# Two-layer trunk: mixer, memory attention, dense FFN, sorted expert mixture

A Trainium2 kernel in Tile, and a series of changes to it. Each change is traced through the code, then its result is given.

The kernel keeps 256 tokens in two fp32 row tiles `h` and runs two layers over them, each a mixer and an attention over a memory, followed by a dense FFN in layer 0 and a mixture of eight experts in layer 1. One `Stream` feeds most of the weights of that pass: raw chunks arrive by DMA from the sync queue into tag "r", and `do_split` makes, of each part not marked full, a rounded hi part on ScalarE and a remainder lo on VectorE, so that three float32r matmuls stand in for one fp32 matmul. `get` splits a few parts ahead of the reader, and `ahead` sets how many raw chunks are loaded in advance. In the expert phase `sort()` ranks experts 1 to 7 by token count into `which`, and every weight load that `dynamic` gives for a place other than 0 takes its expert number from there. Dependencies and pool slots order the engines, and a final pass runs under `tc.If` when an expert holds more rows than its place can take.

## The inputs

The reference program's inputs, by name, type and shape:

~~~text
x: float32 [1, 256, 1024]
mem: float32 [1, 256, 1024]
norm_mix_g: float32 [2, 1024]
w_in: float32 [2, 1024, 2368]
conv_a_w: float32 [2, 31, 384]
conv_a_b: float32 [2, 384]
ln_a_g: float32 [2, 384]
ln_a_b: float32 [2, 384]
conv_b_w: float32 [2, 3, 320]
ln_c_g: float32 [2, 320]
ln_c_b: float32 [2, 320]
gmlp_ws: float32 [2, 5, 128, 128]
gmlp_b: float32 [2, 5, 128]
mix_out_g: float32 [2, 1024]
w_mix_out: float32 [2, 1024, 1024]
norm_x_g: float32 [2, 1024]
norm_mem_g: float32 [2, 1024]
w_xq: float32 [2, 1024, 1024]
w_xkv: float32 [2, 1024, 2048]
w_xo: float32 [2, 1024, 1024]
norm_ffn_g: float32 [2, 1024]
ffn_w_gate: float32 [1, 1024, 2816]
ffn_w_up: float32 [1, 1024, 2816]
ffn_w_down: float32 [1, 2816, 1024]
moe_router: float32 [1, 1024, 8]
moe_w_gate: float32 [1, 8, 1024, 3584]
moe_w_up: float32 [1, 8, 1024, 3584]
moe_w_down: float32 [1, 8, 3584, 1024]
norm_final_g: float32 [1024]
~~~

## The kernel

This version passes the check below. Parts that the changes do not touch are left out, as marked.

~~~python
import contextlib
import numpy as np
import concourse.bass as bass
from concourse import mybir
F32 = mybir.dt.float32
F32R = mybir.dt.float32r
BF16 = mybir.dt.bfloat16
I32 = mybir.dt.int32
AF = mybir.ActivationFunctionType
OP = mybir.AluOpType
AX = mybir.AxisListType
SP_ = mybir.EngineType.SP
P = 128
D = 1024
S = 256
NT = S // P
KC = D // P
AW, BW, CW = 384, 320, 320
AK, BK = 31, 3
HEADS = 4
FF = 2816
NE = 8
FE = 3584
EPS = 1e-6
RSQRT_SEED = 1597463007.0
C_MIX, C_X, C_MEM, C_FFN, C_OUT = 0, 8, 16, 24, 32
C_AW, C_AB, C_BW, C_GB = 40, 133, 136, 145
NCC = 150
KORD = [6, 7, 4, 5, 3, 0, 1, 2]
ORDER = ["L 13 s b k a 4 k 5 k m 8 g 11 r k k 41 k 68 k 30 x t k 183 v1000 v8 33",
         "7 b s a k k k 4 m g 23 k k r k 42 k 86 v 31 t 14 v4 66"]
TAPS = [(3, 4, 1), (3, 4, 2)]
SCALE_A = [1, 1]
ATTEND = ["q0 q1 S0 q2 S1 T0 q3 O0 T1 S2 S3 O1.T2.T3.O2.O3.",
          "q0 q1 S0 q2 T0 S1 q3 T1 O0 S2 S3 O1..T2 T3.O2 O3.."]
FULL = ["1111111110001100", "0110001111101100"]
SPL = [(j * 512, min(512, FF - j * 512)) for j in range((FF + 511) // 512)]
KEPT = 2
R_BUFS = 16
M_BUFS = 8
SPLIT_BUFS = 3
SPLIT_AHEAD = 3
HALF = 64
SMALL = 4
LEAD = 3
NJ = FE // 512
SMALL_BUFS = 24
def trunk(tc, x, xt_in, mem, mt_in, wa, wb, wc, wl0, wk1, wl1, wff, wmoe, cc, tk, moec, ident_d, gfin, out):
    nc = tc.nc
    PE, ACT, DVE, POOL = nc.tensor, nc.scalar, nc.vector, nc.gpsimd
    with contextlib.ExitStack() as c:
        c.enter_context(tc.manual_schedule())
        cp = c.enter_context(tc.tile_pool(name="cp", bufs=1))
        rp = c.enter_context(tc.tile_pool(name="rp", bufs=R_BUFS))
        mp = c.enter_context(tc.tile_pool(name="mp", bufs=M_BUFS))
        hp = c.enter_context(tc.tile_pool(name="hp", bufs=SPLIT_BUFS))
        sp = c.enter_context(tc.tile_pool(name="sp", bufs=SMALL_BUFS))
        pp = c.enter_context(tc.tile_pool(name="pp", bufs=8, space=bass.MemoryType.PSUM))
        n_ = [0]
        def nm(s):
            n_[0] += 1
            return f"{s}{n_[0]}"
        def R(shape, dt=F32, s="r"):
            return rp.tile(shape, dt, name=nm(s), tag="r")
        def M(shape, dt=F32, s="m"):
            return mp.tile(shape, dt, name=nm(s), tag="m")
        def T(shape, dt=F32):
            return sp.tile(shape, dt, name=nm("t"), tag="t")
        def mm(s="mm"):
            return pp.tile([P, 512], F32, name=nm(s), tag="mm")
        h = [cp.tile([P, D], F32, name=f"h{t}") for t in range(NT)]
        ident = cp.tile([P, P], F32, name="ident")
        cct = cp.tile([P, 2 * NCC], F32, name="cct")
        warm = sp.tile([P, 1], F32, name="warm", tag="t")
        nc.gpsimd.memset(warm, 0.0)
        def table(f):
            ACT.activation(warm, warm, f)
        table(AF.Sigmoid)
        xraw = R([P, KC, S], s="xr")
        def load_first():
            nc.sync.dma_start(out=cct, in_=cc)
            for k0, k1 in ((0, 2), (2, 4), (4, 8)):
                nc.sync.dma_start(out=xraw[:, k0:k1], in_=xt_in[:, k0:k1])
        def load_rest():
            nc.sync.dma_start(out=h[0], in_=x[0:P, :])
            nc.sync.dma_start(out=h[1], in_=x[P:S, :])
            nc.sync.dma_start(out=ident, in_=ident_d)
        def col(l, i, n=1):
            return cct[:, l * NCC + i:l * NCC + i + n]
        bg = []
        def pop(n):
            while n and bg:
                q = bg.pop(0)
                q.pop(0)()
                if q:
                    bg.append(q)
                n -= 1
        class Stream:
            def __init__(self, srcs, ahead):
                self.src = srcs
                self.parts = [(i, j, w, f) for i, (_, w, full) in enumerate(srcs) for j, f in enumerate(full)]
                self.ahead = ahead
                self.raw, self.split, self.nd, self.ns, self.i = {}, {}, 0, 0, 0
                self.tiles = {}
                self.wide = False
            def dma(self, upto, then=None):
                while self.nd < min(upto, len(self.src)):
                    a, w, full = self.src[self.nd]
                    n = len(full)
                    r = R([P, n * w], s="w")
                    if callable(a):
# ... lines 112 to 114 left out
                    else:
                        for j in range(n):
                            nc.sync.dma_start(out=r[:, j * w:(j + 1) * w], in_=a[:, j * w:(j + 1) * w])
                            if then and j == 0:
                                then()
                    self.raw[self.nd] = r
                    self.nd += 1
            def do_split(self):
                c, j, w, full = self.parts[self.ns]
                self.dma(c + 1)
                if full:
                    self.split[self.ns] = self.raw[c][:, j * w:(j + 1) * w]
                    self.ns += 1
                    self.dma(c + self.ahead)
                    return
                n = len(self.src[c][2])
                if c not in self.tiles:
                    self.tiles = {c: (hp.tile([P, n * w], F32R, name=nm("hi"), tag="hi"),
                                      hp.tile([P, n * w], F32R, name=nm("lo"), tag="lo"))}
                hi, lo = self.tiles[c]
                m = n - j if self.wide else 1
                ws = slice(j * w, (j + m) * w)
                r = self.raw[c][:, ws]
                ACT.activation(hi[:, ws], r, AF.Copy)
                DVE.tensor_tensor(lo[:, ws], r, hi[:, ws].bitcast(F32), op=OP.subtract)
                for i in range(j, j + m):
                    ws = slice(i * w, (i + 1) * w)
                    self.split[self.ns] = hi[:, ws], lo[:, ws]
                    self.ns += 1
                self.dma(c + self.ahead)
            def get(self, held=0):
                i = self.i
                c0 = self.parts[i - held][0]
                while (self.ns < min(i + 1 + SPLIT_AHEAD, len(self.parts))
                       and self.parts[self.ns][0] < c0 + SPLIT_BUFS):
                    self.do_split()
                self.i += 1
                return self.split.pop(i)
            def many(self, n):
                return [self.get(held=j) for j in range(n)]
        def mm3(ps, ah, al, bh, bl, start, stop):
            PE.matmul(ps, ah, bh, start=start, stop=False)
            PE.matmul(ps, ah, bl, start=False, stop=False)
            PE.matmul(ps, al, bh, start=False, stop=stop)
        def tok(t):
            return slice(t * P, (t + 1) * P)
        def rsqrt(v, n):
# ... lines 162 to 177 left out
        class Rms:
            def __init__(self, src):
                self.src = src
                self.nt = len(src)
                self.ss = T([P, self.nt, 2])
            def sq(self, t, n):
                src = self.src[t][:, n * 512:(n + 1) * 512]
                ACT.activation(M([P, 512], BF16, s="jk"), src, AF.Square, accum_out=self.ss[:, t, n:n + 1])
            def r(self):
                v = T([P, self.nt])
                DVE.tensor_tensor(v, self.ss[:, :, 0], self.ss[:, :, 1], op=OP.add)
                DVE.tensor_scalar(v, v, 1.0 / D, EPS, op0=OP.mult, op1=OP.add)
                return rsqrt(v, self.nt)
            def all(self):
                for t in range(self.nt):
                    for n in range(2):
                        self.sq(t, n)
                return self.r()
        def evict_hl(hi, lo, ps):
            ACT.activation(hi, ps, AF.Copy)
            DVE.tensor_tensor(lo, ps, hi.bitcast(F32), op=OP.subtract)
        def evict_bank(items):
            for hi, lo, ps, g in items:
                ACT.activation(hi, ps, AF.Copy, scale=g)
            for hi, lo, ps, g in items:
                DVE.scalar_tensor_tensor(lo, ps, g, hi.bitcast(F32), op0=OP.mult, op1=OP.subtract)
        class XT:
            def __init__(self, s="xt"):
                self.t = [R([P, 2, 4, S], F32R, s=s) for _ in range(2)]
            def hi(self, k, sl=slice(None)):
                return self.t[k // 4][:, 0, k % 4, sl]
            def lo(self, k, sl=slice(None)):
                return self.t[k // 4][:, 1, k % 4, sl]
        def transpose_in(xt, xs, l, gcol, ks):
            for k0 in range(0, len(ks), 2):
                kk = ks[k0:k0 + 2]
                ps = mm().rearrange("p (k s) -> p k s", k=2)
                for j, k in enumerate(kk):
                    for t in range(NT):
                        PE.transpose(ps[:, j, tok(t)], xs[:, t, k * P:(k + 1) * P], ident)
                evict_bank([(xt.hi(k), xt.lo(k), ps[:, j, :], col(l, gcol + k)) for j, k in enumerate(kk)])
        class Norm:
            def __init__(self, l, gcol, split=True, more=()):
                self.l, self.g, self.split = l, gcol, split
                self.xt = XT() if split else None
                self.xf = None if split else R([P, KC, S], s="xf")
                self.rms = Rms(h + list(more))
            def T(self, t, k0s=(0, 4)):
                for k0 in k0s:
# ... lines 227 to 231 left out
                    if self.split:
                        evict_bank([(self.xt.hi(k, tok(t)), self.xt.lo(k, tok(t)), p_, g) for k, p_, g in src])
                    else:
                        for k, p_, g in src:
                            if k0:
                                ev = lambda k=k, p_=p_, g=g: DVE.tensor_scalar(
                                    self.xf[:, k, tok(t)], p_, g, None, op0=OP.mult)
                                if t:
# ... lines 240 to 244 left out
            def load(self, raw, k0, k1):
                ks = range(k0, k1)
                gs = [col(self.l, self.g + k) for k in ks]
                for k, g in zip(ks, gs):
                    ACT.activation(self.xt.hi(k), raw[:, k, :], AF.Copy, scale=g)
                for k, g in zip(ks, gs):
                    DVE.scalar_tensor_tensor(self.xt.lo(k), raw[:, k, :], g, self.xt.hi(k).bitcast(F32),
                                             op0=OP.mult, op1=OP.subtract)
            def stats(self):
                self.rms.sq(1, 1)
                self.r = self.rms.r()
        def proj_cm(st, xt, ps):
            wh, wl = st.get()
            for k in range(KC):
                w = slice(k * P, (k + 1) * P)
                mm3(ps, wh[:, w], wl[:, w], xt.hi(k), xt.lo(k), k == 0, k == KC - 1)
        def residual(accs, t, n):
            w = slice(n * 512, (n + 1) * 512)
            DVE.tensor_tensor(h[t][:, w], accs[t][n], h[t][:, w], op=OP.add)
        def out_parts(parts, ks, accs, src, first, last, nxt):
            for t in range(NT):
                for n in range(2):
                    w = slice(n * 512, (n + 1) * 512)
                    for i, k in enumerate(ks):
                        a, b = src(k, t)
                        mm3(accs[t][n], a, b, parts[i][0][:, w], parts[i][1][:, w],
                            first and i == 0, last and i == len(ks) - 1)
                    if last:
                        residual(accs, t, n)
                        if t == 1 and n == 0:
                            nxt.T(0)
                        if (t, n) != (1, 1):
                            nxt.rms.sq(t, n)
        def banks():
            return [[mm("acc") for _ in range(2)] for _ in range(NT)]
        def project_out(st, order, src, nxt, hook):
            accs = banks()
            for i, k in enumerate(order[:-3]):
                hook(i)
                out_parts([st.get()], [k], accs, src, i == 0, False, None)
            hook(KC - 3)
            out_parts(st.many(3), order[-3:], accs, src, False, True, nxt)
        mct = cp.tile([P, 256], F32, name="mct")
        rb = mct[:, 0:S]
        class MemRms:
            def load(self):
                self.m = R([P, NT, D], s="mem")
                nc.sync.dma_start(out=self.m, in_=mem.rearrange("(t p) d -> p t d", p=P))
            def rows(self):
                return [self.m[:, t, :] for t in range(NT)]
# ... lines 295 to 300 left out
            def spread(self):
                ps = mm()
                for t in range(NT):
                    PE.matmul(ps[:, tok(t)], self.one, self.d[:, t, :], start=True, stop=True)
                ACT.activation(rb, ps[:, 0:S], AF.Copy)
        mr = MemRms()
        class KV:
# ... lines 308 to 314 left out
            def keep_load(self, c):
                self.raw = R([P, 2, 1024], s="w")
                nc.sync.dma_start(out=self.raw, in_=wl1[c].rearrange("p (j w) -> p j w", j=2))
            def keep_split(self, c):
                hi, lo = R([P, 2, 1024], F32R, s="khi"), R([P, 2, 1024], F32R, s="klo")
                for j in range(2):
                    ACT.activation(hi[:, j], self.raw[:, j], AF.Copy)
                    DVE.tensor_tensor(lo[:, j], self.raw[:, j], hi[:, j].bitcast(F32), op=OP.subtract)
                    self.kept[2 + 2 * c + j] = hi[:, j], lo[:, j]
            def load(self):
                self.mt = R([P, KC, S], s="mt")
                nc.sync.dma_start(out=self.mt, in_=mt_in)
# ... lines 327 to 352 left out
            def split_m(self, halves=(0, 1)):
                if halves[0] == 0:
                    self.ms = XT("ms")
                for i in halves:
# ... lines 357 to 359 left out
                    DVE.tensor_tensor(t[:, 1], src, t[:, 0].bitcast(F32), op=OP.subtract)
            def v_head(self, st, mid=None):
                hd = self.nv
                self.nv += 1
# ... lines 364 to 380 left out
            def kh(self, hd, d, i):
                return self.k[hd // 2][:, i, hd % 2, d, :]
            def vh(self, hd, m, d, i):
                return self.v[hd // 2][:, i, hd % 2, m, d * P:(d + 1) * P]
# ... lines 385 to 399 left out
        def mixer(l, st, kv, norm, start):
# ... lines 401 to 405 left out
            def load_tk():
                nc.sync.dma_start(out=tkt, in_=tk[l])
                nc.gpsimd.memset(wst[64:128, :, 0:64], 0.0)
# ... lines 409 to 417 left out
            def rr(t):
                return norm.r[:, t:t + 1]
# ... lines 420 to 475 left out
            def ln(dst, src, g, b, on_dve):
# ... lines 477 to 493 left out
                def affine(t):
                    DVE.tensor_tensor(dst[t], dst[t], g, op=OP.mult)
                    DVE.tensor_tensor(dst[t], dst[t], b, op=OP.add)
                return stats, affine
            def group_rms(c0, n, on_act):
                ng = n // 64
                ss = T([P, NT * ng])
# ... lines 501 to 547 left out
            def c_gate():
                for t in range(NT):
                    u = y[:, t, AW + BW:]
                    DVE.tensor_tensor(u, cm[t], u, op=OP.mult)
                sq_bc(5, 10)
            yt = XT()
            st_c, af_c = ln(cv, cv, lncg, lncb, 0)
            def affine_c():
                for t in range(NT):
                    af_c(t)
# ... lines 558 to 657 left out
            def osrc(k, t):
                hd, d = k // 2, k % 2
                return tuple(o[hd // 2][:, i, hd % 2, d, tok(t)] for i in range(2))
# ... lines 661 to 668 left out
        later = []
        def pe_later(n=1):
            for _ in range(n):
                if later:
                    later.pop(0)()
        class Step:
            ahead = before = mid = nxt = half = done = None
        def up(st, s, accs, mid=None):
            np_ = s.w // 128
            per = 1024 // s.w
            def part(i, wh, wl, t):
                for j in range(per):
                    k = i * per + j
                    w = slice(j * s.w, (j + 1) * s.w)
                    a, b = s.x(k, t)
                    mm3(accs[t][:, 0:s.w], a, b, wh[:, w], wl[:, w], k == 0, k == KC - 1)
            if mid:
                parts = st.many(np_)
                for t in range(NT):
                    for i in range(np_):
                        part(i, *parts[i], t)
                        if t == 0 and i == np_ // 2 - 1:
                            mid()
            else:
                for i in range(np_):
                    w = st.get()
                    for t in range(NT):
                        part(i, *w, t)
        def act_T(s):
            s.ah, s.al = [], []
            both = R([P, NT, 2, 512], F32R, s="ah")
            for t in range(NT):
# ... lines 701 to 706 left out
                s.al.append(al)
        def down(st, s, hook=None):
            nf = s.w // P
            if s.first:
                s.box["acc"] = banks()
            accs = s.box["acc"]
            def src(f, t):
                fs = slice(f * P, (f + 1) * P)
                return s.ah[t][:, fs], s.al[t][:, fs]
            if s.nxt:
                out_parts(st.many(nf), list(range(nf)), accs, src, False, True, s.nxt)
                return
            for f in range(nf):
                wh, wl = st.get()
                for t in range(NT):
                    for n in range(2):
                        w = slice(n * 512, (n + 1) * 512)
                        mm3(accs[t][n], *src(f, t), wh[:, w], wl[:, w], s.first and f == 0, False)
                if f == nf // 2 - 1 and hook:
                    hook()
# ... lines 727 to 752 left out
            def first_mid():
                norm.T(1)
                table(AF.Silu)
                norm.stats()
# ... lines 757 to 770 left out
        twice = cp.tile([P, HALF], F32, name="twice")
        tri = cp.tile([P, 2, P], BF16, name="tri")
# ... lines 773 to 779 left out
        def route(norm):
# ... lines 781 to 784 left out
            def logits(t, ks):
                for k in ks:
                    PE.matmul(lp[:, t, :], norm.xf[:, k, tok(t)], rt[:, k, :], start=k == 0, stop=k == KC - 1)
# ... lines 788 to 817 left out
            slot = cp.tile([P, NT, NE], F32, name="slot")
            DVE.scalar_tensor_tensor(slot, pos, 1.0, sel, op0=OP.add, op1=OP.mult)
            comb = cp.tile([P, NT, NE], F32, name="comb")
            nmax = cp.tile([P, 1], I32, name="nmax")
            a, dm, ex, w1, w2 = T([P, NT, NE]), T([P, NT, 1]), T([P, NT]), T([P, NT]), T([P, NT])
            slotp = cp.tile([P, NT, NE], F32, name="slotp")
            combp = cp.tile([P, NT, NE], F32, name="combp")
            which = cp.tile([P, NE], I32, name="which")
            bases = cp.tile([P, NE], F32, name="bases")
            no = NE - 1
            sel7 = cp.tile([P, no, no], F32, name="sel7")
            def permute(dst, src):
# ... lines 830 to 833 left out
                DVE.tensor_reduce(dst[:, :, 1:], m, axis=AX.X, op=OP.add)
            def sort():
                n = T([P, NE])
                DVE.tensor_copy(n, cnt)
                mine = n[:, 1:].unsqueeze(2).to_broadcast([P, no, no])
                other = n[:, 1:].unsqueeze(1).to_broadcast([P, no, no])
                a, b = M([P, no, no], s="so"), M([P, no, no], s="so")
                DVE.tensor_tensor(a, mine, other, op=OP.is_gt)
                DVE.tensor_tensor(b, mine, other, op=OP.is_equal)
                DVE.tensor_tensor(b, b, earlier[:, 1:, 1:], op=OP.mult)
                DVE.tensor_tensor(a, a, b, op=OP.add)
                rk = T([P, no])
                DVE.tensor_reduce(rk, a, axis=AX.X, op=OP.add)
                DVE.tensor_scalar(rk, rk, 1.0, None, op0=OP.add)
                ids = iota[:, 0:no]
                DVE.tensor_tensor(sel7, rk.unsqueeze(1).to_broadcast([P, no, no]),
                                  ids.unsqueeze(2).to_broadcast([P, no, no]), op=OP.is_equal)
                DVE.tensor_tensor(a, sel7, ids.unsqueeze(1).to_broadcast([P, no, no]), op=OP.mult)
                wf = T([P, no])
                DVE.tensor_reduce(wf, a, axis=AX.X, op=OP.add)
                DVE.tensor_copy(which[:, 1:], wf)
                permute(slotp, slot)
                DVE.tensor_scalar(bases[:, 1:], rk, SMALL + 0.5, float(P - HALF), op0=OP.is_gt, op1=OP.mult)
                DVE.tensor_scalar(bases[:, 1:], bases[:, 1:], float(HALF), None, op0=OP.add)
                nc.gpsimd.memset(bases[:, 0:1], float(P))
                DVE.tensor_tensor(a[:, 0, :], sel7[:, SMALL - 1, :], n[:, 1:], op=OP.mult)
                mx = T([P, 2])
                DVE.tensor_reduce(mx[:, 0:1], a[:, 0, :], axis=AX.X, op=OP.add)
                DVE.tensor_scalar(mx[:, 0:1], mx[:, 0:1], float(P - HALF), None, op0=OP.add)
                DVE.tensor_reduce(mx[:, 1:2], n, axis=AX.X, op=OP.max)
                DVE.tensor_tensor(mx[:, 0:1], mx[:, 0:1], mx[:, 1:2], op=OP.max)
                DVE.tensor_copy(nmax, mx[:, 0:1])
            def weights():
                POOL.tensor_scalar(one, rank, 0.5, None, op0=OP.is_lt)
                POOL.tensor_tensor(two, sel, one, op=OP.subtract)
                POOL.tensor_tensor(a, two, one, op=OP.subtract)
                POOL.tensor_tensor(a, a, lg, op=OP.mult)
                for w in (4, 2):
                    POOL.tensor_tensor(a[:, :, 0:w], a[:, :, 0:w], a[:, :, w:2 * w], op=OP.add)
                POOL.tensor_tensor(dm, a[:, :, 0:1], a[:, :, 1:2], op=OP.add)
                for t in range(NT):
                    ACT.activation(ex[:, t:t + 1], dm[:, t, :], AF.Exp, scale=r[:, t:t + 1])
                table(AF.Silu)
            def combine():
# ... lines 878 to 884 left out
                permute(combp, comb)
            return (slot, comb, slotp, combp, which, bases, nmax, r, []), weights, sort, combine
        class Final:
            def load(self):
                self.x, self.g = R([P, NT, D], s="fin"), R([P, D], s="gf")
                nc.sync.dma_start(out=self.g, in_=gfin)
                self.rms = Rms(h)
            def r(self):
# ... lines 893 to 901 left out
                return y
            def all(self, part):
                for t, n in ((0, 0), (1, 0), (0, 1), (1, 1)):
                    part(t, n)
                    self.rms.sq(t, n)
                r = self.r()
                for t in range(NT):
                    for n in range(2):
                        w = slice(n * 512, (n + 1) * 512)
                        x = self.x[:, t, w]
                        DVE.scalar_tensor_tensor(x, h[t][:, w], r[:, t:t + 1], self.g[:, w], op0=OP.mult, op1=OP.mult)
                        nc.sync.dma_start(out=out[t * P:(t + 1) * P, w], in_=x)
        class Place:
            def __init__(self, run, i, small):
                self.run, self.i, self.small = run, i, small
                self.n = HALF if small else P
            def gather(self):
                i, n = self.i, self.n
                slot, r, src = self.run.slot, self.run.r, self.run.src
                def one_hot():
                    self.pg = M([P, NT, n], s="pg")
                    self.back_ = M([P, NT, P], s="pb")
                    for t in range(NT):
                        DVE.tensor_scalar(self.pg[:, t, :], iota[:, 0:n], slot[:, t, i:i + 1], r[:, t:t + 1],
                                          op0=OP.is_equal, op1=OP.mult)
                    for t in range(NT):
                        q = P // n
                        DVE.tensor_scalar(self.back_[:, t, :].rearrange("p (q n) -> p q n", q=q),
                                          iota[:, 0:n].unsqueeze(1).to_broadcast([P, q, n]),
                                          slot[:, t, i:i + 1], None, op0=OP.is_equal)
                    self.xg = R([P, KC, 2, n], F32R, s="xg")
                def block(k0):
                    m = 512 // n
                    ps = mm()
                    for j in range(m):
                        kk = slice((k0 + j) * P, (k0 + j + 1) * P)
                        for t in range(NT):
                            PE.matmul(ps[:, j * n:(j + 1) * n], src(t)[:, kk], self.pg[:, t, :],
                                      start=t == 0, stop=t == NT - 1)
                    evict_bank([(self.xg[:, k0 + j, 0], self.xg[:, k0 + j, 1], ps[:, j * n:(j + 1) * n],
                                 col(1, C_FFN + k0 + j)) for j in range(m)])
                def back():
                    ps = mm()
                    for t in range(NT):
                        PE.transpose(ps[:, tok(t)], self.back_[:, t, :], ident)
                    self.scat = M([P, S], F32R, s="sc")
                    ACT.activation(self.scat, ps[:, 0:S], AF.Copy)
                return [one_hot] + [lambda k=k: block(k) for k in range(0, KC, 512 // n)] + [back]
            def prepare(self):
                first, *rest = self.gather()
                first()
                later.extend(rest)
            def half(self, n, acc):
                if not n:
                    self.y = R([P, 2, D], F32R, s="y")
                w = slice(n * 512, (n + 1) * 512)
                evict_hl(self.y[:, 0, w], self.y[:, 1, w], acc)
            def part(self, t, n):
                ps = mm()
                w = slice(n * 512, (n + 1) * 512)
# ... lines 962 to 965 left out
                                         op0=OP.mult, op1=OP.add)
            def done(self):
                later.append(lambda: None)
                for n in range(2):
                    for t in range(NT):
                        later.append(lambda t=t, n=n: self.part(t, n))
        class Block:
            def __init__(self, st, place, j):
                self.st, self.place, self.first, self.last = st, place, j == 0, j == NJ - 1
                self.small = place.small
            def product(self, x, out, items, first, last):
                if self.small:
                    ops = [(x[:, f].rearrange("p i s -> p (i s)"), it[i]) for i in range(2) for f, *it in items]
                else:
                    ops = [(x[:, f, i], w) for f, wh, wl in items for i, w in ((0, wh), (0, wl), (1, wh))]
                for i, (a, w) in enumerate(ops):
                    PE.matmul(out, a, w, start=first and i == 0, stop=last and i == len(ops) - 1)
            def up(self, out):
                for c in range(2):
                    items = []
                    for i, (wh, wl) in enumerate(self.st.many(2)):
                        items += [(4 * c + 2 * i + q, wh[:, q * 512:(q + 1) * 512], wl[:, q * 512:(q + 1) * 512])
                                  for q in range(2)]
                    self.product(self.place.xg, out, items, c == 0, c == 1)
            def copy(self, ps):
                m = M([P, 512], s="gu")
                ACT.activation(m, ps, AF.Copy)
                return m
            def turn(self, m):
                n = self.place.n
                ps = mm()
                for f in range(4):
                    w = m[:, f * P:(f + 1) * P]
                    if self.small:
                        PE.matmul(ps[:, f * n:(f + 1) * n], w, twice, start=True, stop=True)
                    else:
                        PE.transpose(ps[:, f * n:(f + 1) * n], w, ident)
                return ps[:, 0:4 * n]
            def gate(self):
                g = mm()
                self.up(g)
                if self.small:
                    self.g = self.copy(g)
                else:
                    self.a = M([P, 512], s="a")
                    ACT.activation(self.a, g, AF.Silu)
            def value(self):
                u = mm()
                self.up(u)
                if self.small:
                    self.u = self.copy(u)
                else:
                    DVE.tensor_tensor(self.a, u, self.a, op=OP.mult)
            def gated(self):
                if self.small:
                    ps = self.turn(self.g)
                    self.a = M([P, 4 * HALF], s="a")
                    ACT.activation(self.a, ps, AF.Silu)
            def hidden(self):
                n = self.place.n
                if self.small:
                    ps = self.turn(self.u)
                    self.hl = M([P, 4, 2, n], F32R, s="hl")
                    DVE.tensor_tensor(self.a, ps, self.a, op=OP.mult)
                    v = self.a.rearrange("p (f s) -> p f s", f=4)
                else:
                    v = self.turn(self.a).rearrange("p (f s) -> p f s", f=4)
                    self.hl = R([P, 4, 2, n], F32R, s="hl")
                hi, lo = self.hl[:, :, 0], self.hl[:, :, 1]
                ACT.activation(hi, v, AF.Copy)
                DVE.tensor_tensor(lo, v, hi.bitcast(F32), op=OP.subtract)
            def down(self, hook=None, end=None):
                p = self.place
                if self.first:
                    p.acc = [mm("acc") for _ in range(2)]
                for c in range(2):
                    parts = self.st.many(2)
                    for n in range(2):
                        w = slice(n * 512, (n + 1) * 512)
                        items = [(2 * c + i, wh[:, w], wl[:, w]) for i, (wh, wl) in enumerate(parts)]
                        self.product(self.hl, p.acc[n], items, self.first and c == 0, self.last and c == 1)
                        if self.last and c == 1:
                            p.half(n, p.acc[n])
                    if c == 0 and hook:
                        hook()
                if self.last:
                    (end or p.done)()
        class Run:
            def __init__(self, slot, comb, r, saved):
                self.slot, self.comb, self.r, self.saved = slot, comb, r, saved
            def src(self, t):
                return self.saved[0][:, t, :] if self.saved else h[t]
            def save(self):
                self.saved.append(R([P, NT, D], s="hs"))
                for t in range(NT):
                    ACT.activation(self.saved[0][:, t, :], h[t], AF.Copy)
            def blocks(self, st, steps, before):
                fin = Final()
                prev = None
                todo = [Block(st, p, j) for p, j in steps]
                for i, b in enumerate(todo):
                    last = i == len(todo) - 1
                    if i in before:
                        before[i]()
                    if last:
                        fin.load()
                    b.gate()
                    pe_later()
                    if prev:
                        prev.hidden()
                    pe_later()
                    b.value()
                    pe_later()
                    b.gated()
                    if prev:
                        prev.down(b.hidden if last else None)
                    pe_later()
                    prev = b
                while later:
                    pe_later()
                table(AF.Sqrt)
                prev.down(end=lambda: fin.all(prev.place.part))
        def merged():
            large = [(p, j) for p in [0] + list(range(1 + SMALL, NE)) for j in range(NJ)]
            small = [(p, j) for p in range(1, 1 + SMALL) for j in range(NJ)]
            order = large[:LEAD]
            for i in range(max(len(large) - LEAD, len(small))):
                order += small[i:i + 1] + large[LEAD + i:LEAD + i + 1]
            return order
        def chunks(order, at):
            src = []
            for i, (p, j) in enumerate(order):
                src += [at(p, 6 * j + c) for c in range(4)]
                if i:
                    q, k = order[i - 1]
                    src += [at(q, 6 * k + c) for c in (4, 5)]
            q, k = order[-1]
            src += [at(q, 6 * k + c) for c in (4, 5)]
            return [(a, 1024, (False, False)) for a in src]
        where = {}
        def dynamic(p, i):
            if not p:
                return wmoe[0, i]
            def ap():
                if p not in where:
                    where[p] = nc.values_load(where["tile"][0:1, p:p + 1], engines=[SP_], min_val=1, max_val=NE - 1)
                return wmoe[bass.ds(where[p], 1), i].rearrange("o p w -> (o p) w")
            return ap
        def moe(st, routed, weights, sort, combine):
            slot, comb, slotp, combp, which, bases, nmax, r, saved = routed
            where["tile"] = which
            order = merged()
            run = Run(slotp, combp, r, saved)
            places = [Place(run, p, 1 <= p <= SMALL) for p in range(NE)]
            places[0].run = Run(slot, comb, r, saved)
            st.wide = True
            first = places[0].gather()
            later.append(first.pop())
            later.append(combine)
            for i, f in enumerate(first):
                f()
                if i == 0:
                    for _ in range(2):
                        st.do_split()
                    weights()
                    sort()
            st.ahead = R_BUFS - 7
            before = {}
            at = {x: i for i, x in enumerate(order)}
            def add(i, f):
                before.setdefault(i, []).append(f)
            add(LEAD, run.save)
            for p in range(1, NE):
                add(max(1, at[p, 0] - 3), places[p].prepare)
            run.blocks(st, [(places[p], j) for p, j in order],
                       {i: lambda fs=fs: [f() for f in fs] for i, fs in before.items()})
        def moe_rest(routed):
            slot, comb, slotp, combp, which, bases, nmax, r, saved = routed
            here = T([P, NT, NE])
            DVE.tensor_tensor(here, slot, bases.unsqueeze(1).to_broadcast([P, NT, NE]), op=OP.subtract)
            run = Run(here, comb, r, saved)
            places = [Place(run, p, False) for p in range(NE)]
            order = [(p, j) for p in range(NE) for j in range(NJ)]
            st = Stream(chunks(order, lambda p, i: wmoe[p, i]), R_BUFS - 7)
            st.wide = True
            for f in places[0].gather():
                f()
            run.blocks(st, [(places[p], j) for p, j in order],
                       {NJ * p - 1: places[p].prepare for p in range(1, NE)})
        def seq(a, n, w, full=None):
            full = full or (False,) * (n * a.shape[0])
            return [(a[i], w, full[i * n:(i + 1) * n]) for i in range(a.shape[0])]
        def group(l):
            return seq(wa[l], 2, 1024) + seq(wb[l], 2, 3 * BW) + seq(wc[l], 2, 2 * CW)
        def rest(l, a):
            f = tuple(x == "1" for x in FULL[l])
            n = l * KEPT
            f = f[2 * (l + n):14] + (False,) * 8 + f[14:16] + (False,) * 16
            return seq(a[n:], 2, 1024, f)
        one = (FULL[1][0] == "1",), (FULL[1][1] == "1",)
        st = Stream(group(0) + rest(0, wl0) + seq(wff, 2, 1024) + seq(wk1[0:1], 1, 1024, one[0]) + group(1)
                    + seq(wk1[1:2], 1, 1024, one[1]) + rest(1, wl1) + chunks(merged(), dynamic), 3)
        st.dma(2, load_first)
        load_rest()
# ... lines 1170 to 1172 left out
        def start0():
# ... lines 1174 to 1178 left out
            def stats():
                norm.r = norm.rms.all()
            return stats
        norm = mixer(0, st, kv, norm, start0)
        nxt = Norm(0, C_FFN)
        attention(0, st, kv, norm, nxt)
        st.ahead = 4
        kv1 = KV(1)
        norm, nxt = nxt, Norm(1, C_MIX)
        steps = {0: [kv1.load], 1: [kv1.prep], 2: [kv1.split_m]}
        for c in range(KEPT):
            steps.setdefault(c + 1, []).append(lambda c=c: kv1.keep_load(c))
            steps.setdefault(c + 2, []).insert(0, lambda c=c: kv1.keep_split(c))
        dense_ffn(st, norm, nxt, {i: lambda fs=fs: [f() for f in fs] for i, fs in steps.items()})
        st.ahead = 3
        load_moe()
        norm = nxt
        def start1():
            kv1.k_block(st)
            table(AF.Sigmoid)
            norm.T(1)
            norm.stats()
        norm = mixer(1, st, kv1, norm, start1)
        nxt = Norm(1, C_FFN, split=False)
        attention(1, st, kv1, norm, nxt)
        st.ahead = R_BUFS - 2
        routed, *pieces = route(nxt)
        moe(st, routed, *pieces)
        nv = nc.values_load(routed[6][0:1, 0:1], min_val=0, max_val=S)
        with tc.If(nv > P):
            moe_rest(routed)
def _halves(blocks):
    a = np.stack(blocks)
    n = a.shape[0]
    return np.ascontiguousarray(a.reshape(n // 2, 2, P, 1024).transpose(0, 2, 1, 3).reshape(n // 2, P, 2048))
def _cm(w, cols):
    return w[:, cols].reshape(KC, P, P).transpose(1, 0, 2).reshape(P, 1024)
def _groups(a):
# ... lines 1217 to 1221 left out
    out = [ga]
    for c0, n in ((2 * AW, 3 * BW), (2 * AW + 3 * BW, 2 * CW)):
        v = w[:, :, c0:c0 + n]
        out.append(np.ascontiguousarray(
            v.reshape(2, KC // 2, 2, P, n).transpose(0, 1, 3, 2, 4).reshape(2, KC // 2, P, 2 * n)))
    return out
def _dense(l, a):
    def r(o, n):
        return list(range(o, o + n))
# ... lines 1231 to 1244 left out
def _ffn_blocks(wg, wu, wd, spl):
    def up(w, c0, n):
        per = 1024 // n
        b = w[:, c0:c0 + n].reshape(KC // per, per, P, n)
        return [b[i].transpose(1, 0, 2).reshape(P, 1024) for i in range(KC // per)]
    def dn(c0, n):
        return [wd[c0 + f * P:c0 + (f + 1) * P] for f in range(n // P)]
    return [(up(wg, c0, n), up(wu, c0, n), dn(c0, n)) for c0, n in spl]
def _pipeline(steps):
    blocks = []
    prev = None
    for g, u, d in steps:
        blocks += g + u
        if prev is not None:
            blocks += prev
        prev = d
    return blocks + prev
def _layout(a):
    a = {k: np.asarray(v) for k, v in a.items()}
    f = {}
    f["x"] = a["x"][0]
# ... lines 1266 to 1273 left out
    for e in range(NE):
        steps = _ffn_blocks(a["moe_w_gate"][0, e], a["moe_w_up"][0, e], a["moe_w_down"][0, e],
                            [(j * 512, 512) for j in range(NJ)])
        moe.append(_halves([b for s in steps for p in s for b in p]))
    f["wmoe"] = np.stack(moe)
    cc = np.zeros((2, P, NCC), np.float32)
    tk = np.zeros((2, P, 2048), np.float32)
# ... lines 1281 to 1307 left out
_INS = ["x", "x_t", "mem", "mem_t", "wa", "wb", "wc", "wl0", "wk1", "wl1", "wff", "wmoe", "cc", "tk", "moec", "ident", "gfin"]
_OUTS = [((S, D), "float32")]
def kernel(**inputs):
    import concourse.bacc as _bacc
    import concourse.tile as _tile
    from concourse.bass_utils import run_bass_kernel_spmd as _run
    laid = _layout(inputs)
    nc = _bacc.Bacc("TRN2", target_bir_lowering=False, num_devices=1)
    arrays, args = {}, []
    for name in _INS:
        a = np.ascontiguousarray(laid[name])
        arrays[f"in_{name}_dram"] = a
        args.append(nc.dram_tensor(f"in_{name}_dram", a.shape, mybir.dt.from_np(a.dtype), kind="ExternalInput").ap())
    for i, (shape, dtype) in enumerate(_OUTS):
        dt = mybir.dt.from_np(np.dtype(dtype))
        args.append(nc.dram_tensor(f"out_{i}_dram", shape, dt, kind="ExternalOutput").ap())
# ... lines 1324 to 1328 left out
~~~

## The check

Each version is built for the chip and then run in the instruction-level simulator with its race detector on. The run must end, and the outputs must be finite and agree with the reference within bounds. A version can fail by a data race (a PSUM bank conflict among them), a semaphore race, a deadlock, NaN or inf, wrong values, a read of memory that it has not written, or a refusal by the build. The simulator fills memory that was never written with NaN and refuses most reads of bytes that still belong to an earlier tile. Tile gives a tile its slot at its first write; tiles of one tag take their slots in the order in which the code first writes them, while other ready work may be reordered; a deadlock over slots is found when the kernel is built.

## Change 1, to the kernel above

~~~diff
--- before.py
+++ after.py
@@ -36,10 +36,11 @@
 FULL = ["1111111110001100", "0110001111101100"]
 SPL = [(j * 512, min(512, FF - j * 512)) for j in range((FF + 511) // 512)]
 KEPT = 2
-R_BUFS = 16
+R_BUFS = 22
 M_BUFS = 8
-SPLIT_BUFS = 3
-SPLIT_AHEAD = 3
+SPLIT_BUFS, SPLIT_AHEAD = 3, 3
+WIDE_BUFS, WIDE_AHEAD = 5, 8
+WIDE_LOAD = 7
 HALF = 64
 SMALL = 4
 LEAD = 3
@@ -53,7 +54,6 @@
         cp = c.enter_context(tc.tile_pool(name="cp", bufs=1))
         rp = c.enter_context(tc.tile_pool(name="rp", bufs=R_BUFS))
         mp = c.enter_context(tc.tile_pool(name="mp", bufs=M_BUFS))
-        hp = c.enter_context(tc.tile_pool(name="hp", bufs=SPLIT_BUFS))
         sp = c.enter_context(tc.tile_pool(name="sp", bufs=SMALL_BUFS))
         pp = c.enter_context(tc.tile_pool(name="pp", bufs=8, space=bass.MemoryType.PSUM))
         n_ = [0]
@@ -129,8 +129,8 @@
                     return
                 n = len(self.src[c][2])
                 if c not in self.tiles:
-                    self.tiles = {c: (hp.tile([P, n * w], F32R, name=nm("hi"), tag="hi"),
-                                      hp.tile([P, n * w], F32R, name=nm("lo"), tag="lo"))}
+                    self.tiles = {c: (R([P, n * w], F32R, s="hi"),
+                                      R([P, n * w], F32R, s="lo"))}
                 hi, lo = self.tiles[c]
                 m = n - j if self.wide else 1
                 ws = slice(j * w, (j + m) * w)
@@ -145,8 +145,8 @@
             def get(self, held=0):
                 i = self.i
                 c0 = self.parts[i - held][0]
-                while (self.ns < min(i + 1 + SPLIT_AHEAD, len(self.parts))
-                       and self.parts[self.ns][0] < c0 + SPLIT_BUFS):
+                ahead, bufs = (WIDE_AHEAD, WIDE_BUFS) if self.wide else (SPLIT_AHEAD, SPLIT_BUFS)
+                while self.ns < min(i + 1 + ahead, len(self.parts)) and self.parts[self.ns][0] < c0 + bufs:
                     self.do_split()
                 self.i += 1
                 return self.split.pop(i)
@@ -980,8 +980,10 @@
                     ops = [(x[:, f, i], w) for f, wh, wl in items for i, w in ((0, wh), (0, wl), (1, wh))]
                 for i, (a, w) in enumerate(ops):
                     PE.matmul(out, a, w, start=first and i == 0, stop=last and i == len(ops) - 1)
-            def up(self, out):
+            def up(self, out, mid=None):
                 for c in range(2):
+                    if c and mid:
+                        mid()
                     items = []
                     for i, (wh, wl) in enumerate(self.st.many(2)):
                         items += [(4 * c + 2 * i + q, wh[:, q * 512:(q + 1) * 512], wl[:, q * 512:(q + 1) * 512])
@@ -1009,9 +1011,9 @@
                 else:
                     self.a = M([P, 512], s="a")
                     ACT.activation(self.a, g, AF.Silu)
-            def value(self):
+            def value(self, mid=None):
                 u = mm()
-                self.up(u)
+                self.up(u, mid)
                 if self.small:
                     self.u = self.copy(u)
                 else:
@@ -1022,15 +1024,14 @@
                     self.a = M([P, 4 * HALF], s="a")
                     ACT.activation(self.a, ps, AF.Silu)
             def hidden(self):
+                if self.small:
+                    DVE.tensor_tensor(self.a, self.turn(self.u), self.a, op=OP.mult)
+                else:
+                    self.a = self.turn(self.a)
+            def parts(self):
                 n = self.place.n
-                if self.small:
-                    ps = self.turn(self.u)
-                    self.hl = M([P, 4, 2, n], F32R, s="hl")
-                    DVE.tensor_tensor(self.a, ps, self.a, op=OP.mult)
-                    v = self.a.rearrange("p (f s) -> p f s", f=4)
-                else:
-                    v = self.turn(self.a).rearrange("p (f s) -> p f s", f=4)
-                    self.hl = R([P, 4, 2, n], F32R, s="hl")
+                self.hl = (M if self.small else R)([P, 4, 2, n], F32R, s="hl")
+                v = self.a.rearrange("p (f s) -> p f s", f=4)
                 hi, lo = self.hl[:, :, 0], self.hl[:, :, 1]
                 ACT.activation(hi, v, AF.Copy)
                 DVE.tensor_tensor(lo, v, hi.bitcast(F32), op=OP.subtract)
@@ -1074,11 +1075,14 @@
                     if prev:
                         prev.hidden()
                     pe_later()
-                    b.value()
+                    b.value(prev and prev.parts)
                     pe_later()
                     b.gated()
+                    def hidden():
+                        b.hidden()
+                        b.parts()
                     if prev:
-                        prev.down(b.hidden if last else None)
+                        prev.down(hidden if last else None)
                     pe_later()
                     prev = b
                 while later:
@@ -1129,7 +1133,7 @@
                         st.do_split()
                     weights()
                     sort()
-            st.ahead = R_BUFS - 7
+            st.ahead = WIDE_LOAD
             before = {}
             at = {x: i for i, x in enumerate(order)}
             def add(i, f):
@@ -1146,7 +1150,7 @@
             run = Run(here, comb, r, saved)
             places = [Place(run, p, False) for p in range(NE)]
             order = [(p, j) for p in range(NE) for j in range(NJ)]
-            st = Stream(chunks(order, lambda p, i: wmoe[p, i]), R_BUFS - 7)
+            st = Stream(chunks(order, lambda p, i: wmoe[p, i]), WIDE_LOAD)
             st.wide = True
             for f in places[0].gather():
                 f()
@@ -1201,7 +1205,7 @@
         norm = mixer(1, st, kv1, norm, start1)
         nxt = Norm(1, C_FFN, split=False)
         attention(1, st, kv1, norm, nxt)
-        st.ahead = R_BUFS - 2
+        st.ahead = 6 * LEAD - 3
         routed, *pieces = route(nxt)
         moe(st, routed, *pieces)
         nv = nc.values_load(routed[6][0:1, 0:1], min_val=0, max_val=S)
~~~

The change moves the hi and lo split tiles from hp into rp, raises R_BUFS to 22, gives wide streams their own split window and load depth, sets st.ahead before route to 6 * LEAD - 3, and separates parts() from hidden(). Two things are to be checked: whether the tiles live together under tag "r" fit 22 slots, and whether every dynamic weight load is issued after sort() writes which.

Outside the wide phase `get` still splits at most three chunks, so six slots join the 16 that rp had: 22. In the steady wide phase five pairs (10), six raw chunks ahead, three xg, hs, y and one hl make at most 22. A deeper first burst only makes a lookahead split wait while the first gate's matmuls free chunk 0's pair. The slots suffice.

`merged()` opens with `large[:LEAD]`, three blocks of place 0, and `chunks` lists 4 + 6 + 6 = 16 chunks for them, 0 to 15. Chunk 16 is `at(1, 0)`, whose `ap()` loads a register from `where["tile"]`, that is which.

`project_out` ends on `st.many(3)`. Its last get counts from the last-but-one chunk, so the window of three reaches expert chunk 0 only. In moe, with `st.wide` set, the two `st.do_split()` calls take chunks 1 and 2. The second calls `self.dma` with 2 + 15 = 17 and so loads chunk 16. `sort()` and its `DVE.tensor_copy(which[:, 1:], wf)` come after, so the register is loaded from bytes of which that nothing has written.

Verdict: it reads memory that it has not written, or goes out of bounds.

Result: the version read memory that it had not written, or went out of bounds.

~~~text
RuntimeError: Attempt to read data for sbuf tensor which_5674 (id: 594) accessed memory that's uninitialized
~~~

## Change 2, to the kernel above

~~~diff
--- before.py
+++ after.py
@@ -53,7 +53,6 @@
         cp = c.enter_context(tc.tile_pool(name="cp", bufs=1))
         rp = c.enter_context(tc.tile_pool(name="rp", bufs=R_BUFS))
         mp = c.enter_context(tc.tile_pool(name="mp", bufs=M_BUFS))
-        hp = c.enter_context(tc.tile_pool(name="hp", bufs=SPLIT_BUFS))
         sp = c.enter_context(tc.tile_pool(name="sp", bufs=SMALL_BUFS))
         pp = c.enter_context(tc.tile_pool(name="pp", bufs=8, space=bass.MemoryType.PSUM))
         n_ = [0]
@@ -129,8 +128,8 @@
                     return
                 n = len(self.src[c][2])
                 if c not in self.tiles:
-                    self.tiles = {c: (hp.tile([P, n * w], F32R, name=nm("hi"), tag="hi"),
-                                      hp.tile([P, n * w], F32R, name=nm("lo"), tag="lo"))}
+                    self.tiles = {c: (R([P, n * w], F32R, s="hi"),
+                                      R([P, n * w], F32R, s="lo"))}
                 hi, lo = self.tiles[c]
                 m = n - j if self.wide else 1
                 ws = slice(j * w, (j + m) * w)
~~~

The change removes the pool hp and allocates the hi and lo tiles of Stream.do_split from rp under tag "r", with R_BUFS and the load depths left as they are. Two things are to be checked: whether the raw, hi, lo and other tiles live together under tag "r" fit 16 slots, and whether every split tile keeps its slot until the last matmul that reads it.

The last slice of `SPL` is 256 wide, so the dense FFN ends in `out_parts(st.many(nf), ...)` with two parts. `get` runs three parts ahead: past the last wff chunk and the one-part `wk1[0:1]` chunk into the first wa chunk. Two pairs and the third hi hold 5 slots. With `st.ahead = 4`, that third chunk's raw tile and two more hold 3, and both of `act_T` holds 1. For kv1, `keep_split` holds 4, ms 2, and mt 1, since `FULL` blocks are used unsplit in fp32. That is 16, and the third lo needs another.

That lo is queued on VectorE ahead of the `residual` adds, and `tc.manual_schedule()` keeps that order. `nxt.T(0)` on the tensor engine needs h[0] from those adds and stands before the (1, 1) products, the last readers of the first pair and both. The wk1 pair, the third hi and kv1's seven wait for layer 1, the raw tiles for splits at or behind this lo. The circle is closed.

A split tile is released only after its last reader, so none is lost early.

Verdict: it deadlocks.

Result: the version deadlocked.

~~~text
DeadlockException: Deadlock detected!
Tile lo472_3469 (needed by I-3471, InstTensorTensor from kernel.py::138) is waiting for a slot of tag 'r' of pool 'rp' (bufs=16); all of that tag's slots are held by ah465_3425, hi462_3407, hi468_3450, hi471_3468, khi359_2585, khi391_2816, klo360_2586, klo392_2817, lo463_3408, lo469_3451, ms361_2591, ms362_2592, mt297_2160, w461_3365, w464_3411, w470_3454.
If the tiles on a line above must be live at the same time, raise bufs= for their tag or give some of them another tag.
  line 1323, in kernel: with _tile.TileContext(nc) as tc:
~~~

## Change 3, to the kernel above

~~~diff
--- before.py
+++ after.py
@@ -36,10 +36,11 @@
 FULL = ["1111111110001100", "0110001111101100"]
 SPL = [(j * 512, min(512, FF - j * 512)) for j in range((FF + 511) // 512)]
 KEPT = 2
-R_BUFS = 16
+R_BUFS = 22
 M_BUFS = 8
-SPLIT_BUFS = 3
-SPLIT_AHEAD = 3
+SPLIT_BUFS, SPLIT_AHEAD = 3, 3
+WIDE_BUFS, WIDE_AHEAD = 5, 8
+WIDE_LOAD = 7
 HALF = 64
 SMALL = 4
 LEAD = 3
@@ -53,7 +54,6 @@
         cp = c.enter_context(tc.tile_pool(name="cp", bufs=1))
         rp = c.enter_context(tc.tile_pool(name="rp", bufs=R_BUFS))
         mp = c.enter_context(tc.tile_pool(name="mp", bufs=M_BUFS))
-        hp = c.enter_context(tc.tile_pool(name="hp", bufs=SPLIT_BUFS))
         sp = c.enter_context(tc.tile_pool(name="sp", bufs=SMALL_BUFS))
         pp = c.enter_context(tc.tile_pool(name="pp", bufs=8, space=bass.MemoryType.PSUM))
         n_ = [0]
@@ -129,8 +129,8 @@
                     return
                 n = len(self.src[c][2])
                 if c not in self.tiles:
-                    self.tiles = {c: (hp.tile([P, n * w], F32R, name=nm("hi"), tag="hi"),
-                                      hp.tile([P, n * w], F32R, name=nm("lo"), tag="lo"))}
+                    self.tiles = {c: (R([P, n * w], F32R, s="hi"),
+                                      R([P, n * w], F32R, s="lo"))}
                 hi, lo = self.tiles[c]
                 m = n - j if self.wide else 1
                 ws = slice(j * w, (j + m) * w)
@@ -145,8 +145,8 @@
             def get(self, held=0):
                 i = self.i
                 c0 = self.parts[i - held][0]
-                while (self.ns < min(i + 1 + SPLIT_AHEAD, len(self.parts))
-                       and self.parts[self.ns][0] < c0 + SPLIT_BUFS):
+                ahead, bufs = (WIDE_AHEAD, WIDE_BUFS) if self.wide else (SPLIT_AHEAD, SPLIT_BUFS)
+                while self.ns < min(i + 1 + ahead, len(self.parts)) and self.parts[self.ns][0] < c0 + bufs:
                     self.do_split()
                 self.i += 1
                 return self.split.pop(i)
@@ -980,8 +980,10 @@
                     ops = [(x[:, f, i], w) for f, wh, wl in items for i, w in ((0, wh), (0, wl), (1, wh))]
                 for i, (a, w) in enumerate(ops):
                     PE.matmul(out, a, w, start=first and i == 0, stop=last and i == len(ops) - 1)
-            def up(self, out):
+            def up(self, out, mid=None):
                 for c in range(2):
+                    if c and mid:
+                        mid()
                     items = []
                     for i, (wh, wl) in enumerate(self.st.many(2)):
                         items += [(4 * c + 2 * i + q, wh[:, q * 512:(q + 1) * 512], wl[:, q * 512:(q + 1) * 512])
@@ -1009,9 +1011,9 @@
                 else:
                     self.a = M([P, 512], s="a")
                     ACT.activation(self.a, g, AF.Silu)
-            def value(self):
+            def value(self, mid=None):
                 u = mm()
-                self.up(u)
+                self.up(u, mid)
                 if self.small:
                     self.u = self.copy(u)
                 else:
@@ -1022,15 +1024,14 @@
                     self.a = M([P, 4 * HALF], s="a")
                     ACT.activation(self.a, ps, AF.Silu)
             def hidden(self):
+                if self.small:
+                    DVE.tensor_tensor(self.a, self.turn(self.u), self.a, op=OP.mult)
+                else:
+                    self.a = self.turn(self.a)
+            def parts(self):
                 n = self.place.n
-                if self.small:
-                    ps = self.turn(self.u)
-                    self.hl = M([P, 4, 2, n], F32R, s="hl")
-                    DVE.tensor_tensor(self.a, ps, self.a, op=OP.mult)
-                    v = self.a.rearrange("p (f s) -> p f s", f=4)
-                else:
-                    v = self.turn(self.a).rearrange("p (f s) -> p f s", f=4)
-                    self.hl = R([P, 4, 2, n], F32R, s="hl")
+                self.hl = (M if self.small else R)([P, 4, 2, n], F32R, s="hl")
+                v = self.a.rearrange("p (f s) -> p f s", f=4)
                 hi, lo = self.hl[:, :, 0], self.hl[:, :, 1]
                 ACT.activation(hi, v, AF.Copy)
                 DVE.tensor_tensor(lo, v, hi.bitcast(F32), op=OP.subtract)
@@ -1074,11 +1075,14 @@
                     if prev:
                         prev.hidden()
                     pe_later()
-                    b.value()
+                    b.value(prev and prev.parts)
                     pe_later()
                     b.gated()
+                    def hidden():
+                        b.hidden()
+                        b.parts()
                     if prev:
-                        prev.down(b.hidden if last else None)
+                        prev.down(hidden if last else None)
                     pe_later()
                     prev = b
                 while later:
@@ -1129,7 +1133,7 @@
                         st.do_split()
                     weights()
                     sort()
-            st.ahead = R_BUFS - 7
+            st.ahead = WIDE_LOAD
             before = {}
             at = {x: i for i, x in enumerate(order)}
             def add(i, f):
@@ -1146,7 +1150,7 @@
             run = Run(here, comb, r, saved)
             places = [Place(run, p, False) for p in range(NE)]
             order = [(p, j) for p in range(NE) for j in range(NJ)]
-            st = Stream(chunks(order, lambda p, i: wmoe[p, i]), R_BUFS - 7)
+            st = Stream(chunks(order, lambda p, i: wmoe[p, i]), WIDE_LOAD)
             st.wide = True
             for f in places[0].gather():
                 f()
@@ -1201,7 +1205,7 @@
         norm = mixer(1, st, kv1, norm, start1)
         nxt = Norm(1, C_FFN, split=False)
         attention(1, st, kv1, norm, nxt)
-        st.ahead = R_BUFS - 2
+        st.ahead = 6 * LEAD - 4
         routed, *pieces = route(nxt)
         moe(st, routed, *pieces)
         nv = nc.values_load(routed[6][0:1, 0:1], min_val=0, max_val=S)
~~~

The change moves the hi and lo split tiles from hp into rp, raises R_BUFS to 22, gives wide streams their own split window and load depth, sets st.ahead before route to 6 * LEAD - 4, and separates parts() from hidden(). Two things are to be checked: whether every dynamic weight load is issued after sort() writes which, and whether the tiles live together under tag "r" fit 22 slots.

`merged()` starts with three blocks of place 0, for which `chunks` lists 4, 6 and 6 chunks. Chunks 0 to 15 are therefore static, and 16 is the first that goes through `ap()`. `project_out` closes on `st.many(3)`, whose last get counts from the last-but-one chunk, so its window of three ends at expert chunk 0. In moe, with `st.wide` set, the two `st.do_split()` calls take chunks 1 and 2 and call `self.dma` with 15 and 16. Loading stops at chunk 15, `sort()` writes which, and every `values_load` of a place follows.

In narrow streams the window of three chunks needs six slots beside the 16 that rp had: 22. At the first wide get, pairs 0 to 3 (8), hi of chunk 4, raw chunks 4 to 15 (12) and xg fill 22. The next lo waits, but the gate's matmuls on chunk 0 read only tiles already written and free two slots. Later, five pairs (10), six raw chunks, three xg, hs, y and one hl come to at most 22. `parts()` still writes hl before its block's `down`.

Verdict: it passes the check.

Result: the version passed the check.
